# A change to a kernel

A Trainium2 kernel in Tile for eight cores. Each change is traced through the code before it is run; then its result is given, and at the end why.

## The inputs

From the reference program:

~~~python
D_MODEL = 1024
BATCH = 1
SEQ = 128
DEPTH = 1
DEC_BATCH = 1
DEC_SEQ = 2048
PAST_LEN = 128
GRID_W = 64
D_MIX = D_MODEL
D_RNN = D_MIX // 2
D_HY = D_MIX - D_RNN
N_RNN_HEADS = 8
RNN_HEAD_DIM = D_RNN // N_RNN_HEADS
RG_CONV_W = 4
RG_C = 8.0
HY_CONV_W = 3
HY_ORDER = 2
HY_BANDS = 16
HY_EMB = 1 + 2 * HY_BANDS
HY_FH = 64
HY_DECAY_TARGET = 1e-2
HY_DECAY_PCT_SHORT = 0.3
HY_DECAY_PCT_LONG = 1.5
D_FF = ((8 * D_MODEL // 3 + 127) // 128) * 128
FFN_CONV_W = 3
D_IN = 2 * D_RNN + 3 * D_HY
N_MOD = 6
EPS = 1e-6
kernel_name = 'hymba_rglru_hyena_prefix_dit_step'
~~~

The reference program's inputs, by name, type and shape, before any split over the cores:

~~~text
x_prompt: bfloat16 [1, 128, 1024]
x_sample: bfloat16 [1, 2048, 1024]
state_rglru: bfloat16 [1, 1, 2, 512]
c: bfloat16 [1, 1024]
c_ctx: bfloat16 [1024]
w_ada: bfloat16 [1, 1024, 6144]
b_ada: bfloat16 [1, 6144]
g_norm1: bfloat16 [1, 1024]
g_norm2: bfloat16 [1, 1024]
w_in: bfloat16 [1, 1024, 2560]
rg_conv_w: bfloat16 [1, 4, 512]
rg_conv_b: bfloat16 [1, 512]
rg_gate_w: bfloat16 [1, 2, 2, 8, 64, 64]
rg_gate_b: bfloat16 [1, 2, 2, 512]
rg_a: bfloat16 [1, 2, 512]
hy_conv_w: bfloat16 [1, 3, 1536]
hy_conv_b: bfloat16 [1, 1536]
hf_w1: bfloat16 [1, 33, 64]
hf_b1: bfloat16 [1, 64]
hf_w2: bfloat16 [1, 64, 64]
hf_b2: bfloat16 [1, 64]
hf_w3: bfloat16 [1, 64, 2048]
hf_freq: bfloat16 [1, 2, 64]
hy_bias: bfloat16 [1, 2, 512]
g_rnn_out: bfloat16 [1, 512]
g_hy_out: bfloat16 [1, 512]
w_out: bfloat16 [1, 1024, 1024]
w_up: bfloat16 [1, 1024, 5632]
ffn_conv_w: bfloat16 [1, 3, 3, 2816]
ffn_conv_b: bfloat16 [1, 2816]
w_down: bfloat16 [1, 2816, 1024]
g_final: bfloat16 [1024]
~~~

## The kernel

This version passes the check below. Parts that the changes do not touch are left out, as marked.

~~~python
import math
import numpy as np
import ml_dtypes
import concourse.bass as bass
import concourse.tile as tile
from concourse.libnrt import PhysicalAddress, logical_to_physical_core_id
from concourse.kernels.custom_comms.operand import get_peer_info
from concourse import mybir
BF = mybir.dt.bfloat16
F32 = mybir.dt.float32
AF = mybir.ActivationFunctionType
OP = mybir.AluOpType
GROUPS = [list(range(8))]
MESH = ("core_a", "core_b", "hbm")
D = 1024
L = 2048
LP = 128
FF = 2816
NF = 22
T = 272
EPS = 1e-6
MAGIC = 12582912.0
def input_shard_spec():
    return {
        "w_ada": (None, None, MESH),
        "b_ada": (None, MESH),
        "rg_gate_w": (None, None, None, MESH, None, None),
        "rg_conv_w": (None, None, MESH),
        "rg_conv_b": (None, MESH),
        "rg_gate_b": (None, None, None, MESH),
        "rg_a": (None, None, MESH),
        "state_rglru": (None, None, None, MESH),
        "hy_bias": (None, None, MESH),
    }
def _bf(x):
    return np.ascontiguousarray(x).astype(ml_dtypes.bfloat16)
# ... lines 37 to 57 left out
def _feat(pos, n):
    t = (pos / max(n - 1, 1)).astype(np.float32)
    om = (2.0 * math.pi * pos / n).astype(np.float32)
    bands = np.linspace(1e-4, 15, 16, dtype=np.float32)
    ang = om[:, None] * bands[None, :]
    ft = np.concatenate([t[:, None], np.cos(ang), np.sin(ang)], -1).astype(np.float32)
    hi = ft.astype(ml_dtypes.bfloat16).astype(np.float32)
    lo = ft - hi
    return np.concatenate([hi, lo], 1).T
def _feat_tables():
    b = np.arange(129)
    top = np.concatenate([16 * b + a for a in range(8)]).astype(np.float32)
    bot = np.concatenate([16 * b + a for a in range(8, 16)]).astype(np.float32)
    pr = np.arange(129).astype(np.float32)
    ft = np.concatenate([_feat(top, L), _feat(pr, LP)], 1)
    fb = np.concatenate([_feat(bot, L), _feat(pr, LP)], 1)
    return _bf(np.concatenate([ft, fb], 1))
# ... lines 75 to 89 left out
def kernel(tc, ins, outs):
    nc = tc.nc
    out_p, out_s, out_st = outs[0], outs[1], outs[2]
    V, S, PE, G, SY = nc.vector, nc.scalar, nc.tensor, nc.gpsimd, nc.sync
# ... lines 94 to 102 left out
    def mkpool(nm, side=None):
        P = tc.tile_pool(name=nm, bufs=1, **({"side": side} if side else {}))
        return P, P.__enter__()
# ... lines 106 to 111 left out
    PS = tc.tile_pool(name="ps", bufs=1, space=bass.MemoryType.PSUM)
    ps = PS.__enter__()
    psum = lambda shape=(128, 1024), dt=F32, name="ps": ps.tile(list(shape), dt, tag="ps", name=name, bufs=3)
    def psr(shape=(128, 512), dt=F32, name="psr"):
        return ps.tile(list(shape), dt, tag="psr", name=name, bufs=2)
    rows = p0.tile([128, 128], BF, name="rows")
    rowb = p0.tile([32, 128], BF, name="rowb")
    rowc = p0.tile([32, 128], BF, name="rowc")
    gw = p0.tile([128, 2, 128], BF, name="gw")
    w2b = pm.tile([128, 128], BF, name="w2b")
    w3 = p0.tile([128, 2, 2, 2, 64], BF, name="w3")
# ... lines 123 to 128 left out
    epsc = p0.tile([128, 1], F32, name="epsc")
    V.memset(epsc[:], EPS)
    tab = p0.tile([128, 2560], BF, name="tab")
    F1P, F1N = tab[:, 0:256], tab[:, 256:512]
    C16, S16, NS16 = tab[:, 512:640], tab[:, 640:768], tab[:, 768:896]
    CS, NSC = tab[:, 512:768], tab[:, 768:1024]
    TWFC, TWFS = tab[:, 1024:1152], tab[:, 1152:1280]
    TWIC, TWIS = tab[:, 1280:1408], tab[:, 1408:1536]
    GC, GS = tab[:, 1536:1664], tab[:, 1664:1792]
    NCS, NC16, NGC = tab[:, 1792:2048], tab[:, 1792:1920], tab[:, 2048:2176]
    IDN, ONES, BLK = tab[:, 2176:2304], tab[:, 2304:2432], tab[:, 2432:2560]
    wada = pm.tile([128, 8, 768], BF, name="wada")
    xo = pm.tile([128, 3, D], BF, name="xo")
    feat = pm.tile([66, 2322], BF, name="feat")
    w1s = pm.tile([66, 64], BF, name="w1s")
    dec = pm.tile([128, 34, 64], BF, name="dec")
    win = pin.tile([128, 8, 2560], BF, name="win")
    mask = p0.tile([128, 2], F32, name="mask")
    hyb = p0.tile([128, 3, 64], BF, name="hyb")
    hbias = p0.tile([1, 2, 64], BF, name="hbias")
    wo = pwo.tile([128, 8, D], BF, name="wo")
# ... lines 150 to 154 left out
    S.dma_start(out=rowc[0:8, :], in_=r8(ins["c"][0, :]))
    S.dma_start(out=rowc[8:16, :], in_=r8(ins["c_ctx"][:]))
# ... lines 157 to 161 left out
    G.dma_start(out=rowc[16:22, :], in_=r8(ins["b_ada"][0, :]))
    G.dma_start(out=rowc[22:30, :], in_=r8(ins["g_norm1"][0, :]))
    G.dma_start(out=row2(15, 16), in_=dup(ins["hf_b1"][:, :], 1))
    G.dma_start(out=row2(16, 17), in_=dup(ins["hf_b2"][:, :], 1))
    G.dma_start(out=row2(17, 19), in_=dup(ins["hf_freq"][0], 2))
    G.dma_start(out=row2(0, 4), in_=dup(ins["rg_conv_w"][0], 4))
    G.dma_start(out=row2(4, 5), in_=dup(ins["rg_conv_b"][:, :], 1))
    G.dma_start(out=row2(5, 7), in_=ins["rg_gate_b"][0].rearrange("h g c -> g h c"))
    G.dma_start(out=row2(7, 8), in_=ins["rg_a"][0:1])
    G.dma_start(out=row2(8, 9), in_=ins["state_rglru"][0, 0:1])
# ... lines 172 to 179 left out
    cols = p0.tile([128, 128], F32, name="cols")
    colb = p0.tile([128, 32], F32, name="colb")
    cb0 = p0.tile([128, 32], F32, name="cb0")
    sil = p0.tile([128, 8, 2], BF, name="sil")
    with tc.high_priority():
# ... lines 185 to 188 left out
        modl = p0.tile([128, 6, 2], F32, name="modl")
# ... lines 190 to 195 left out
        moda = p0.tile([128, 8, 12], F32, name="moda")
# ... lines 197 to 212 left out
    xoT = p0.tile([128, 8, T], BF, name="xoT")
# ... lines 214 to 220 left out
    for s in range(8):
        sq = pin.tile([128, T], BF, name="sq", bufs=3)
# ... lines 223 to 227 left out
    r0 = pin.tile([128, T], BF, name="r0")
    S.activation(r0[:], pq[:, 0:T], AF.Abs_reciprocal_sqrt, bias=epsc[:], scale=1.0 / D)
    xh0 = pin.tile([128, 8, T], BF, name="xh0")
    for s in range(8):
        V.tensor_tensor(xh0[:, s, :], xoT[:, s, :], r0[:], OP.mult)
    s1 = p0.tile([128, 8, 2], F32, name="s1")
    s2 = p0.tile([128, 8, 2], F32, name="s2")
    xn0 = xh0
    SEG = [(0, 256, 0), (256, 16, 1)]
# ... lines 237 to 244 left out
    kern = pj.tile([128, 2, 2, 8, 16, 8], BF, name="kern")
    kernp = pj.tile([128, 2, 2, 64], BF, name="kernp")
    def kern_part(half, ac):
        pk = psum((128, 8, 128))
        for a8 in range(8):
            a = ac * 8 + a8
            if half == 0:
                ph, off = a, 0
            elif a == 0:
                ph, off = 0, 1
            else:
                ph, off = 16 - a, 0
            c0 = (ph % 8) * 129 + off
            PE.matmul(pk[:, a8, :], sn2[:, c0:c0 + 128],
                      w3[:, half, ph // 8].rearrange("p o c -> p (o c)"), start=True, stop=True)
        for o in range(2):
            V.tensor_tensor(
                kern[:, o, half, :, ac * 8:ac * 8 + 8, :].rearrange("p g a c -> p a g c"),
                pk[:, :, o * 64:o * 64 + 64].rearrange("p a (g c) -> p a g c", c=8),
                dec[:, half * 16 + ac * 8:half * 16 + ac * 8 + 8, :].rearrange("p a (g c) -> p a g c", c=8),
                OP.mult)
    def kern_bias():
        for o in range(2):
            V.tensor_tensor(kern[0:1, o, 0, :, 0, :], kern[0:1, o, 0, :, 0, :],
                            hbias[0:1, o, :].rearrange("p (g c) -> p g c", c=8), OP.add)
        pk = psr((128, 2, 128))
        for half in range(2):
            PE.matmul(pk[:, half, :], sn2[:, 1032 + half:1032 + half + 128],
                      w3[:, half, 0].rearrange("p o c -> p (o c)"), start=True, stop=True)
        for o in range(2):
            V.tensor_tensor(kernp[:, o], pk[:, :, o * 64:o * 64 + 64], dec[:, 32:34, :], OP.mult)
            V.tensor_tensor(kernp[0:1, o, 0, :], kernp[0:1, o, 0, :], hbias[0:1, o, :], OP.add)
    def bt(nm, shape):
        return pf.tile(shape, BF, name=nm, tag=nm, bufs=3 if nm in ("fA", "fB", "fX") else 2)
    def twiddle(src, cr, sr):
        A = bt("fA", [128, 4, 2, 128])
        B = bt("fB", [128, 4, 2, 128])
        cb = cr.unsqueeze(1).to_broadcast([128, 8, 128])
        sb = sr.unsqueeze(1).to_broadcast([128, 8, 128])
        sv = src.rearrange("p g r f -> p (g r) f")
        V.tensor_tensor(A[:].rearrange("p g r f -> p (g r) f"), sv, cb, OP.mult)
        V.tensor_tensor(B[:].rearrange("p g r f -> p (g r) f"), sv, sb, OP.mult)
        return A, B
    def accum(out, terms):
        for j, (l, r) in enumerate(terms):
            PE.matmul(out, l, r, start=(j == 0), stop=(j == len(terms) - 1))
    def evac(px):
        X = bt("fX", [128, 4, 2, 128])
        S.copy(X[:].rearrange("p g r f -> p (g r f)"), px[:])
        return X
    def stage2(AB):
        A, B = AB
        Z = bt("fZ", [128, 2, 4, 128])
        V.tensor_tensor(Z[:, 0], A[:, :, 0, :], B[:, :, 1, :], OP.add)
        V.tensor_tensor(Z[:, 1], A[:, :, 1, :], B[:, :, 0, :], OP.subtract)
        p2 = psum((128, 2, 512))
        zr = Z[:, 0].rearrange("p g f -> p (g f)")
        zi = Z[:, 1].rearrange("p g f -> p (g f)")
        accum(p2[:, 0, :], [(C16, zr), (S16, zi)])
        accum(p2[:, 1, :], [(C16, zi), (NS16, zr)])
        return p2
    khat = pj.tile([128, 2, 2, 2, 512], BF, name="khat")
    khp = pj.tile([64, 2, 2, 128], BF, name="khp")
    snds = [(pm if j < 2 else pj).tile([128, 8, T], BF, name="snd%d" % j) for j in range(3)]
    rr = [pj.tile([128, 8, T], BF, name="rr%d" % j) for j in range(3)]
    V.memset(snds[2][64:128], 0.0)
    XL = 2 + L + 16
    PR = XL + 2
    xq = pj.tile([128, PR + LP + 2], BF, name="xq")
    hyB = pj.tile([64, PR + LP + 2], BF, name="hyB")
    hyA = pj.tile([128, PR + LP + 2], BF, name="hyA")
    for z in (xq, hyA, hyB):
        G.memset(z[:, 0:2], 0.0)
        G.memset(z[:, 2 + L:PR], 0.0)
        G.memset(z[:, PR + LP:PR + LP + 2], 0.0)
    def proj(m, dst, half, ps_=None):
        pp = (ps_ or psum)((128, 512))
        for k in range(8):
            PE.matmul(pp[:, 0:T], win[:, k, m * 128:m * 128 + 128], xn0[:, k, :], start=(k == 0), stop=(k == 7))
        j = m % 4
        S.copy(dst[64 * half:64 * half + 64, 2 * j, :], pp[0:64, 0:T])
        (S.copy if m >= 8 else V.tensor_copy)(dst[64 * half:64 * half + 64, 2 * j + 1, :], pp[64:128, 0:T])
    dcv = pj.tile([128, 5, 128], BF, name="dcv")
    dha = pj.tile([128, 3, 128], BF, name="dha")
    dhb = pj.tile([64, 3, 64], BF, name="dhb")
    sumw = pj.tile([128, 2, 128], BF, name="sumw")
    spt = p0.tile([128, 4], F32, name="spt")
    hgb = p0.tile([128, 2], F32, name="hgb")
    def small_consts():
        V.memset(dcv[:], 0.0)
        V.memset(sumw[:], 0.0)
        lo, hi = slice(0, 64), slice(64, 128)
        for k in range(4):
            V.tensor_scalar(dcv[lo, k, lo], IDN[lo, lo], colb[lo, k:k + 1], None, OP.mult)
            V.tensor_scalar(dcv[hi, 4 - k, hi], IDN[hi, hi], colb[hi, k:k + 1], None, OP.mult)
        for k in range(3):
            V.tensor_scalar(dha[:, k, :], IDN, colb[:, 9 + k:10 + k], None, OP.mult)
            V.tensor_scalar(dhb[:, k, :], IDN[lo, lo], colb[lo, 12 + k:13 + k], None, OP.mult)
        V.tensor_copy(sumw[lo, 0, hi], IDN[lo, lo])
        V.tensor_copy(sumw[hi, 1, hi], IDN[hi, hi])
    def softplus_consts():
        V.tensor_copy(colb[:, 30:31], sn2[:, NP - 1:NP])
        V.tensor_scalar(spt[:, 0:1], colb[:, 7:8], -1.0, 0.0, OP.mult, OP.max)
        V.scalar_tensor_tensor(spt[:, 3:4], colb[:, 30:31], 0.0, colb[:, 7:8], OP.mult, OP.add)
        S.activation(spt[:, 1:2], spt[:, 3:4], AF.Abs)
        S.activation(spt[:, 1:2], spt[:, 1:2], AF.Exp, scale=-1.0)
        S.activation(spt[:, 1:2], spt[:, 1:2], AF.Ln, bias=1.0)
        V.tensor_tensor(spt[:, 2:3], spt[:, 0:1], spt[:, 1:2], OP.add)
        V.tensor_scalar(spt[:, 0:1], spt[:, 2:3], 4.0, None, OP.mult)
        V.tensor_scalar(spt[:, 1:2], spt[:, 2:3], -4.0, None, OP.mult)
        V.tensor_scalar(hgb[:], colb[:, 5:7], 0.5, None, OP.mult)
    rv = lambda j, p0_, p1_: rr[j][p0_:p1_, :, 0:256]
    rpv = lambda j, p0_, p1_: rr[j][p0_:p1_, :, 256:272]
    t3 = lambda ap, n: ap.rearrange("p (r t) -> p r t", t=n)
    CCX = tc.collective(replica_groups=GROUPS, shared_outs=[r[:] for r in rr], sems=3)
    ccx = CCX.__enter__()
    def exch(j):
        ccx.remote_dma_broadcast_einops(rr[j][:], snds[j][:], remote_sem=ccx.sems[j], rearrange="R p S c -> S p R c")
        ccx.wait_inc(ccx.sems[j], 16, acquire=[rr[j][:]])
    NP = 1161
    sn = pm.tile([128, NP], BF, name="sn")
    sn2 = pm.tile([128, NP], BF, name="sn2")
    frb = p0.tile([128, 4], F32, name="frb")
    pt = psr((128, 32), BF)
    PE.transpose(pt[:], rowb[:], IDN[0:32, 0:32])
    zz = p0.tile([128, 1], F32, name="zz")
    V.tensor_scalar(zz[:], s1[:, 0, 0:1], 0.0, None, OP.mult)
    V.tensor_scalar(colb[:], pt[:], zz[:], None, OP.add)
    V.tensor_scalar(frb[:, 0:2], colb[:, 17:19], 1.0 / (2 * math.pi), None, OP.mult)
    V.tensor_tensor(frb[:, 2:4], frb[:, 0:2], colb[:, 15:17], OP.mult)
    def mlp_layer(lay):
# ... lines 376 to 385 left out
        for ch in range(3):
            cs = slice(387 * ch, 387 * ch + 387)
            v = pm.tile([128, 387], F32, name="mlpv", bufs=2)
            t = pm.tile([128, 387], F32, name="mlpt", bufs=1)
            S.activation(v[:], pzs[ch][:], AF.Identity, scale=frb[:, lay:lay + 1], bias=frb[:, 2 + lay:3 + lay])
            V.tensor_scalar(t[:], v[:], MAGIC, MAGIC, OP.add, OP.subtract)
            V.tensor_tensor(v[:], v[:], t[:], OP.subtract)
            S.activation((sn if lay == 0 else sn2)[:, cs], v[:], AF.Sin, scale=6.283185)
    mlp_layer(0)
    for m in range(4):
        proj(m, snds[0], 0)
    for m in range(4):
        proj(4 + m, snds[0], 1)
    exch(0)
    G.tensor_copy(t3(xq[0:64, 2:2 + L], 256), rv(0, 0, 64))
    G.tensor_copy(t3(xq[0:64, PR:PR + LP], 16), rpv(0, 0, 64))
    G.tensor_copy(xq[64:128, 2:2 + L], xq[0:64, 2:2 + L][:, ::-1])
    G.tensor_copy(xq[64:128, PR:PR + LP], xq[0:64, PR:PR + LP][:, ::-1])
    V.tensor_copy(win[64:65, 0, 2048:2049], snds[0][64:65, 7, 0:1])
    SY.dma_start(out=win[:, :, 2048:2560], in_=wiv[:, :, 2048:2560])
    SY.dma_start(out=tab[:, 0:2176], in_=tab_d[:, 0:2176])
    SY.dma_start(out=hyb[:], in_=ins["hy_conv_b"].rearrange("x (g c) -> x g c", g=3)[:, :, bass.ds(pid * 64, 64)]
                 .to_broadcast([128, 3, 64]))
# ... lines 409 to 413 left out
    for h in range(2):
        SY.dma_start(out=wo[64 * h:64 * h + 64],
                     in_=ins["w_out"][0, 512 * (1 - h):512 * (1 - h) + 512, :].rearrange("(s p) d -> p s d", p=64))
    cwr = p0.tile([128, 2, 128], BF, name="cwr")
# ... lines 418 to 421 left out
    cwc = p0.tile([128, 256], F32, name="cwc")
# ... lines 423 to 427 left out
    softplus_consts()
    small_consts()
    for m in range(4):
        proj(8 + m, snds[1], 0)
    kern_part(0, 0)
    kern_part(0, 1)
    for m in range(4):
        proj(12 + m, snds[1], 1)
    exch(1)
    kern_part(1, 0)
    kern_part(1, 1)
    kern_bias()
    PM.__exit__(None, None, None)
    snd = pj.tile([128, 8, T], BF, name="snd")
    sts = p0.tile([128, 1], F32, name="sts")
    PD, pd = mkpool("pd", "right")
    sp4, nsp4 = spt[:, 0:1], spt[:, 1:2]
    NT = L + LP
    MS = tc.manual_schedule(engines={mybir.EngineType.PE, mybir.EngineType.Activation, mybir.EngineType.DVE,
                                     mybir.EngineType.Pool})
    MS.__enter__()
    free_at = {"P": 1.0, "A": 1.0, "D": 3.0, "G": 3.0}
    done_at = {"xq": 0.0, "ex0": 0.0, "ex1": 4.0, "wo": 0.0}
    depth = {"psum": 3, "psr": 2, "fA": 3, "fB": 3, "fX": 3, "fZ": 2}
    allocs = {k: [] for k in depth}
    def merge(threads):
        live = []
        for prio, g in threads:
            live.append([prio, 0.0, next(g), g])
        while live:
            best = []
            for th in live:
                prio, ready, (eng, dur, need), g = th
                t = max(ready, free_at[eng])
                ok = True
                for ev in need.get("dep", ()):
                    if ev not in done_at:
                        ok = False
                        break
                    t = max(t, done_at[ev] + 0.1)
                for tag in need.get("alloc", "").split():
                    a = allocs[tag]
                    if len(a) >= depth[tag]:
                        r = a[len(a) - depth[tag]][0]
                        if r is None:
                            ok = False
                        else:
                            t = max(t, r + 0.1)
                if ok:
                    best.append((t, prio, th))
            assert best, [(th[0], th[2]) for th in live]
            tmin = min(b[0] for b in best)
            t, prio, th = min((b for b in best if b[0] <= tmin + slack), key=lambda b: (b[1], b[0]))
            eng, dur, need = th[2]
            free_at[eng] = t + dur
            th[1] = t + dur + 0.2
            for tag in need.get("alloc", "").split():
                need[tag] = [None]
                allocs[tag].append(need[tag])
            for sl in need.get("free", ()):
                sl[0] = t + dur
            if "done" in need:
                done_at[need["done"]] = t + dur
            try:
                th[2] = next(th[3])
            except StopIteration:
                live.remove(th)
    def list_slots(al):
        return [al[2][t] for t in al[2]["alloc"].split()]
    def on(eng, dur, **need):
        return (eng, dur, need)
    def g_twiddle(X, xs, cr, sr):
        sv = X[:].rearrange("p g r f -> p (g r) f")
        res = []
        for nm, row in (("fA", cr), ("fB", sr)):
            al = on("D", 0.6, alloc=nm, free=[xs] if res else [])
            yield al
            T_ = bt(nm, [128, 4, 2, 128])
            V.tensor_tensor(T_[:].rearrange("p g r f -> p (g r) f"), sv,
                            row.unsqueeze(1).to_broadcast([128, 8, 128]), OP.mult)
            res += [T_, al[2][nm]]
        return res
    def g_forward(mm, dep):
        al = on("P", 1.0, alloc="psum", dep=dep)
        yield al
        px = psum((128, 1024))
# ... lines 514 to 516 left out
        X = evac(px)
        A, sa, B, sb = yield from g_twiddle(X, xa[2]["fX"], TWFC, TWFS)
        za = on("D", 0.34, alloc="fZ")
        yield za
        Z = bt("fZ", [128, 2, 4, 128])
        V.tensor_tensor(Z[:, 0], A[:, :, 0, :], B[:, :, 1, :], OP.add)
        yield on("D", 0.34, free=[sa, sb])
        V.tensor_tensor(Z[:, 1], A[:, :, 1, :], B[:, :, 0, :], OP.subtract)
# ... lines 525 to 532 left out
    def t_kern(o):
        for c in range(2):
            def mm(px):
                for g4 in range(4):
                    g = c * 4 + g4
                    PE.matmul(px[:, g4 * 256:g4 * 256 + 256], kern[:, o, 0, g].rearrange("p a c -> p (a c)"),
                              F1P, start=True, stop=False)
                    PE.matmul(px[:, g4 * 256:g4 * 256 + 256], kern[:, o, 1, g].rearrange("p a c -> p (a c)"),
                              F1N, start=False, stop=True)
            p2, al = yield from g_forward(mm, ())
            yield on("A", 0.9, free=[al], done="kh%d%d" % (o, c))
            S.copy(khat[:, o, c].rearrange("p r n -> p (r n)"), p2[:].rearrange("p r n -> p (r n)"))
    def t_kernp():
        for o in range(2):
            al = on("P", 0.25, alloc="psr")
            yield al
            pp = psr((64, 256))
            PE.matmul(pp[:], kernp[:, o, 0, :], F1P, start=True, stop=False)
            PE.matmul(pp[:], kernp[:, o, 1, :], F1N, start=False, stop=True)
            yield on("D", 0.33, free=list_slots(al), done="khp%d" % o)
            V.tensor_copy(khp[:, o].rearrange("p r n -> p (r n)"), pp[:])
    pools = {}
    def t_proj2():
        for m in range(4):
            al = on("P", 0.9, alloc="psum")
            yield al
            pp = psum((128, 512))
            for k in range(8):
                PE.matmul(pp[:, 0:T], win[:, k, (16 + m) * 128:(16 + m) * 128 + 128], xn0[:, k, :],
                          start=(k == 0), stop=(k == 7))
            yield on("A", 0.6, free=list_slots(al))
            S.copy(snds[2][0:64, 2 * m, :], pp[0:64, 0:T])
            S.copy(snds[2][0:64, 2 * m + 1, :], pp[64:128, 0:T])
        yield on("G", 1.5)
        exch(2)
        CCX.__exit__(None, None, None)
        PIN.__exit__(None, None, None)
        PWU = tc.tile_pool(name="pwu", bufs=1)
        pwu = PWU.__enter__()
        wupg = pwu.tile([128, 8, FF], BF, name="wupg")
        wupv = ins["w_up"][0].rearrange("(k p) n -> p k n", p=128)
        pools.update(PWU=PWU, wupg=wupg, wupv=wupv)
        G.tensor_copy(wupg[0:1, :, 0:1], rr[2][0:1, :, 0:1])
        for k in range(0, 8, 2):
            SY.dma_start(out=wupg[:, k:k + 2, :], in_=wupv[:, k:k + 2, FF:2 * FF])
        yield on("G", 3.0, done="ex2")
    xc = pd.tile([128, NT], BF, name="xc")
    av = pd.tile([128, NT], F32, name="av")
    bv = pd.tile([128, NT], F32, name="bv")
    tq = pd.tile([128, NT], F32, name="tq")
    hh = xc
    CH = [(0, 512), (512, 512), (1024, 512), (1536, 512), (2048, 128)]
    vP = pd.tile([128, 8, 16, 8], BF, name="vP")
    x1P = pd.tile([128, 8, 16, 8], BF, name="x1P")
    x2P = pd.tile([128, 8, 16, 8], BF, name="x2P")
    vp = pd.tile([128, 3, 64], BF, name="vp")
    zP0 = pd.tile([128, 8, 16, 8], BF, name="zP0")
    hp32 = pd.tile([128, LP], F32, name="hp32")
# ... lines 591 to 593 left out
    def ctap(out, src, wts, base, step):
        for k in range(3):
            PE.matmul(out, src[:, base + k:base + k + 127 * step + 1:step], wts[:, k, :], start=(k == 0), stop=(k == 2))
    def t_v():
        yield on("D", 0.7, dep=("ex1",), done="hyA")
        V.tensor_copy(t3(hyA[:, 2:2 + L], 256), rv(1, 0, 128))
        V.tensor_copy(t3(hyA[:, PR:PR + LP], 16), rpv(1, 0, 128))
        for a8 in range(2):
            al = on("P", 1.7, alloc="psum")
            yield al
            pa1 = psum()
            for q in range(8):
                ctap(pa1[:, q * 128:q * 128 + 128], hyA, dha, 1 + a8 * 8 + q, 16)
            for j, dst in enumerate((vP, x1P)):
                src = pa1[:].rearrange("p (a c) -> p a c", c=128)[:, :, 64 * j:64 * j + 64]
                yield on("D", 0.6, free=list_slots(al) if j else [], done="vx%d%d" % (a8, j))
                V.tensor_tensor(dst[:, :, a8 * 8:a8 * 8 + 8, :].rearrange("p g a c -> p a g c"),
                                src.rearrange("p a (g c) -> p a g c", c=8), hybb(j), OP.add)
    def t_x2():
        yield on("D", 0.7, dep=("ex2",), done="hyB")
        V.tensor_copy(t3(hyB[:, 2:2 + L], 256), rv(2, 0, 64))
        V.tensor_copy(t3(hyB[:, PR:PR + LP], 16), rpv(2, 0, 64))
        for a8 in range(2):
            al = on("P", 0.9, alloc="psr")
            yield al
            pa1 = psr()
            for q in range(8):
                ctap(pa1[:, q * 64:q * 64 + 64], hyB, dhb, 1 + a8 * 8 + q, 16)
            yield on("D", 0.35, free=list_slots(al), done="x2%d" % a8)
            V.tensor_tensor(x2P[:, :, a8 * 8:a8 * 8 + 8, :].rearrange("p g a c -> p a g c"),
                            pa1[:].rearrange("p (a g c) -> p a g c", g=8, c=8), hybb(2), OP.add)
    def t_prompt():
        al = on("P", 0.2, alloc="psr", dep=("hyA",))
        yield al
        pp = psr()
        ctap(pp[:, 0:128], hyA, dha, PR - 1, 1)
        yield on("D", 0.14, free=list_slots(al))
        V.tensor_tensor(vp[:, 0:2].rearrange("p j c -> p (j c)"), pp[:, 0:128],
                        hyb[:, 0:2].rearrange("p j c -> p (j c)"), OP.add)
        al = on("P", 0.2, alloc="psr", dep=("hyB",))
        yield al
        pp = psr()
        ctap(pp[:, 0:64], hyB, dhb, PR - 1, 1)
        yield on("D", 0.07, free=list_slots(al))
        V.tensor_tensor(vp[:, 2], pp[:, 0:64], hyb[:, 2], OP.add)
        curp = vp[:, 0, :]
        for o in range(2):
            al = on("P", 0.15, alloc="psr", dep=("khp%d" % o,))
            yield al
            ppp = psr((64, 256))
            PE.matmul(ppp[:], curp, F1P, start=True, stop=True)
            Xp = bt("Xp", [64, 2, 128])
            yield on("A", 0.27, free=list_slots(al))
            S.copy(Xp[:].rearrange("p r n -> p (r n)"), ppp[:])
            Ap, Bp, Yp = bt("ppA", [64, 2, 128]), bt("ppB", [64, 2, 128]), bt("ppY", [64, 2, 128])
            yield on("D", 0.6)
            V.tensor_tensor(Ap[:], Xp[:], khp[:, o, 0].unsqueeze(1).to_broadcast([64, 2, 128]), OP.mult)
            V.tensor_tensor(Bp[:], Xp[:], khp[:, o, 1].unsqueeze(1).to_broadcast([64, 2, 128]), OP.mult)
            V.tensor_tensor(Yp[:, 0], Ap[:, 0], Bp[:, 1], OP.subtract)
            V.tensor_tensor(Yp[:, 1], Ap[:, 1], Bp[:, 0], OP.add)
            al = on("P", 0.15, alloc="psr")
            yield al
            ptp = psr((128, 2, 64), BF)
            for r in range(2):
                PE.transpose(ptp[:, r, :], Yp[:, r, :], IDN[0:64, 0:64])
            Wp = bt("ppW", [128, 2, 64])
            yield on("A", 0.16, free=list_slots(al))
            S.copy(Wp[:], ptp[:])
            al = on("P", 0.1, alloc="psr")
            yield al
            pqp = psr((128, 64))
            PE.matmul(pqp[:], GC, Wp[:, 0, :], start=True, stop=False)
            PE.matmul(pqp[:], GS, Wp[:, 1, :], start=False, stop=True)
            zp = pd.tile([128, 64], BF, name="zp%d" % o)
            yield on("D", 0.07, free=list_slots(al))
            V.scalar_tensor_tensor(zp[:], pqp[:], 16.0, vp[:, 1 + o, :], OP.mult, OP.mult)
            curp = zp[:]
        al = on("P", 0.1, alloc="psr")
        yield al
        ptp = psr((64, 128), BF)
        PE.transpose(ptp[:], curp, IDN)
        yield on("D", 0.14, free=list_slots(al))
        V.tensor_copy(snd[0:64, :, 256:272], ptp[:].rearrange("p (s t) -> p s t", t=16))
    def t_conv(c):
        cs = slice(c * 4, c * 4 + 4)
        for o, (src, nv, mul) in enumerate(((vP, zP0[:], x1P), (zP0, cur_g, x2P))):
            v2 = lambda t: t[:].rearrange("p g r n -> p (g r n)").rearrange("p (r n) -> p r n", r=2)
            def mm(px):
                for g4 in range(4):
                    PE.matmul(px[:, g4 * 256:g4 * 256 + 256], src[:, c * 4 + g4].rearrange("p a c -> p (a c)"), F1P,
                              start=True, stop=True)
            p2, al = yield from g_forward(mm, ("vx00", "vx10") if o == 0 else ())
            xa = on("A", 0.9, alloc="fX", free=[al])
            yield xa
            X2 = v2(bt("fX", [128, 4, 2, 128]))
            S.copy(X2, p2[:])
            AB = []
            for r, nm in enumerate(("fA", "fB")):
                al = on("D", 0.6, alloc=nm, dep=("kh%d%d" % (o, c),), free=[xa[2]["fX"]] if r else [])
                yield al
                T_ = v2(bt(nm, [128, 4, 2, 128]))
                V.tensor_tensor(T_, X2, khat[:, o, c, r].unsqueeze(1).to_broadcast([128, 2, 512]), OP.mult)
                AB += [T_, al[2][nm]]
            A, sa, B, sb = AB
            al = on("P", 2.1, alloc="psum", free=[sa, sb])
            yield al
            p3 = psum((128, 4, 2, 128))
            for g4 in range(4):
                gs = slice(g4 * 128, g4 * 128 + 128)
                accum(p3[:, g4].rearrange("p r n -> p (r n)"),
                      [(A[:, 0, gs], CS), (A[:, 1, gs], NSC), (B[:, 1, gs], NCS), (B[:, 0, gs], NSC)])
            xa = on("A", 0.9, alloc="fX", free=[al[2]["psum"]])
            yield xa
            X3 = evac(p3)
            A, sa, B, sb = yield from g_twiddle(X3, xa[2]["fX"], TWIC, TWIS)
            al = on("P", 1.0, alloc="psum", free=[sa, sb])
            yield al
            p4 = psum((128, 512))
            accum(p4[:].rearrange("p (g n) -> p g n", g=4),
                  [(GC, A[:, :, 0, :]), (GS, A[:, :, 1, :]), (NGC, B[:, :, 1, :]), (GS, B[:, :, 0, :])])
            dep = ("vx01", "vx11") if o == 0 else ("x20", "x21")
            yield on("D", 0.6, free=list_slots(al), dep=dep, done="z%d%d" % (o, c))
            V.tensor_tensor(nv[:, cs], p4[:].rearrange("p (g a c) -> p g a c", a=16, c=8), mul[:, cs], OP.mult)
    def t_back():
        for a8 in range(2):
            al = on("P", 0.5, alloc="psum", dep=("z10", "z11"))
            yield al
            pz = psum((64, 8, 128), BF)
            for q in range(8):
                PE.transpose(pz[:, q, :], cur[:, a8 * 8 + q, :], IDN)
            dst = snd[0:64, :, 0:256].rearrange("p s (b a) -> p s b a", a=16)[:, :, :, a8 * 8:a8 * 8 + 8]
            yield on("D" if a8 else "A", 0.9, free=list_slots(al))
            (V.tensor_copy if a8 else S.copy)(dst, pz[:].rearrange("p q (s b) -> p s b q", s=8))
    tis = {}
    def t_gate(i):
        t0, n = CH[i]
        sl = slice(t0, t0 + n)
        base = t0 if t0 < L else PR - 2
        f = n / 512.0
        al = on("P", 1.2 * f, alloc="psr", dep=("xc%d" % (i - 1) if i else "xq",))
        yield al
        pc = psr()
        for k in range(5):
            PE.matmul(pc[:, 0:n], dcv[:, k, :], xq[:, base + k:base + k + n], start=(k == 0), stop=(k == 4))
        yield on("A", 0.57 * f + 0.05, free=list_slots(al), done="xc%d" % i)
        S.activation(xc[:, sl], pc[:, 0:n], AF.Identity, bias=colb[:, 4:5])
        al = on("P", 0.5 * f, alloc="psum")
        yield al
        pg = psum((128, 2, 512))
        for q in range(2):
            PE.matmul(pg[:, q, 0:n], gw[:, q, :], xc[:, sl], start=True, stop=True)
        dep = []
        if i >= 1:
            dep.append("bv%d" % (i - 1))
        if i >= 2:
            dep.append("tq%d" % (i - 2))
        yield on("A", 0.57 * f + (0.05 if i else 1.3), dep=dep)
        tr = pd.tile([128, 512], F32, name="tr", bufs=2)
        ti = pd.tile([128, 512], F32, name="ti", bufs=1)
        S.activation(ti[:, 0:n], pg[:, 1, 0:n], AF.Tanh, bias=hgb[:, 1:2], scale=0.5)
        yield on("A", 0.57 * f + 0.05, free=list_slots(al), done="ti%d" % i)
        S.activation(tr[:, 0:n], pg[:, 0, 0:n], AF.Tanh, bias=hgb[:, 0:1], scale=0.5)
        tis[i] = (tr, ti)
        yield on("A", 0.7 * f, done="av%d" % i)
        S.activation(av[:, sl], tr[:, 0:n], AF.Exp, bias=nsp4, scale=nsp4)
        yield on("A", 0.7 * f, done="g%d" % i)
        S.activation(tq[:, sl], tr[:, 0:n], AF.Tanh, bias=sp4, scale=sp4)
    def t_bv(i):
        t0, n = CH[i]
        sl = slice(t0, t0 + n)
        yield on("D", 0.6 * n / 512.0, dep=("ti%d" % i,), done="bv%d" % i)
        tr, ti = tis[i]
        V.scalar_tensor_tensor(bv[:, sl], ti[:, 0:n], 1.0, xc[:, sl], OP.add, OP.mult)
    def t_sq(i):
        t0, n = CH[i]
        sl = slice(t0, t0 + n)
        yield on("G", 1.25 * n / 512.0, dep=("g%d" % i,))
        tr, ti = tis[i]
        G.tensor_tensor(tr[:, 0:n], av[:, sl], av[:, sl], OP.mult)
        yield on("D", 0.6 * n / 512.0, done="tq%d" % i)
        V.scalar_tensor_tensor(tq[:, sl], tr[:, 0:n], 1.0, tq[:, sl], OP.add, OP.mult)
    def t_root():
        for h, (u0, u1) in enumerate(((0, 1024), (1024, NT))):
            yield on("A", 1.1 if h else 2.3, done="sq%d" % h, dep=tuple("tq%d" % q for q in range(5)))
            S.activation(tq[:, u0:u1], tq[:, u0:u1], AF.Sqrt, scale=0.25)
        yield on("A", 3.3, done="gelu")
        S.activation(rr[0][64:128], rr[0][64:128], AF.Gelu_apprx_tanh)
    def t_scan():
        for q, (u0, u1) in enumerate(((0, 512), (512, 1024), (1024, 1536), (1536, 2048), (2048, NT))):
            yield on("G", 1.25 * (u1 - u0) / 512.0, dep=("sq%d" % (q // 2 if q < 4 else 1),), done="b%d" % q)
            G.tensor_tensor(bv[:, u0:u1], bv[:, u0:u1], tq[:, u0:u1], OP.mult)
    def t_rnn():
        yield on("D", 2.3, dep=("b1",))
        V.tensor_tensor_scan(hh[:, 0:1024], av[:, 0:1024], bv[:, 0:1024], colb[:, 8:9], OP.mult, OP.add)
        V.tensor_copy(colb[:, 31:32], hh[:, 1023:1024])
        yield on("D", 2.3, dep=("b3",))
        V.tensor_tensor_scan(hh[:, 1024:L], av[:, 1024:L], bv[:, 1024:L], colb[:, 31:32], OP.mult, OP.add)
        yield on("D", 0.5, dep=("b4",))
        V.tensor_tensor_scan(hp32[:], av[:, L:NT], bv[:, L:NT], 0.0, OP.mult, OP.add)
        V.tensor_copy(hh[:, L:NT], hp32[:])
        V.tensor_copy(sts[:], hp32[:, LP - 1:LP])
        for (t0, n) in CH:
            f = n / 512.0
            al = on("P", 0.5 * f, alloc="psr")
            yield al
            ph = psr()
            rev = hh[:, L - t0 - n:L - t0] if t0 < L else hh[:, L:NT]
            PE.matmul(ph[:, 0:n], sumw[:, 0, :], hh[:, t0:t0 + n], start=True, stop=False)
            PE.matmul(ph[:, 0:n], sumw[:, 1, :], rev[:, ::-1], start=False, stop=True)
            yield on("D", 0.6 * f, free=list_slots(al), dep=("gelu",))
            if t0 < L:
                sl = (slice(64, 128), slice(t0 // 256, t0 // 256 + 2), slice(0, 256))
                V.tensor_tensor(snd[sl], ph[64:128, :].rearrange("p (s t) -> p s t", t=256), rr[0][sl], OP.mult)
            else:
                sl = (slice(64, 128), slice(0, 8), slice(256, 272))
                V.tensor_tensor(snd[sl], ph[64:128, 0:128].rearrange("p (s t) -> p s t", t=16), rr[0][sl], OP.mult)
    def t_wo():
        for j in range(2):
            al = on("P", 0.1, alloc="psr", dep=("wo",))
            yield al
            pt = psr((128, 128), BF)
            PE.transpose(pt[:], cwr[:, j, :], IDN)
            yield on("D", 0.14, free=list_slots(al))
            V.tensor_copy(cwc[:, j * 128:j * 128 + 128], pt[:])
        al = on("P", 0.1, alloc="psr")
        yield al
        pt = psr((128, 128), BF)
        PE.transpose(pt[:], rows[:], IDN)
        yield on("D", 0.14, free=list_slots(al))
        V.tensor_copy(cols[:], pt[:])
        for s_ in range(8):
            for h in range(2):
                yield on("G", 1.25)
                w = wo[:, s_, 512 * h:512 * h + 512]
                G.tensor_tensor(w, w, cols[:, 40 + s_:41 + s_].to_broadcast([128, 512]), OP.mult)
    names = ("kern0", "kern1", "kernp", "v", "x2", "proj2", "conv0", "conv1", "prompt", "back", "scan", "rnn",
             "wo", "root", "gate0", "gate1", "gate2", "gate3", "gate4", "bv0", "bv1", "bv2", "bv3", "bv4",
             "sq0", "sq1", "sq2", "sq3", "sq4")
    threads = (t_kern(0), t_kern(1), t_kernp(), t_v(), t_x2(), t_proj2(), t_conv(0), t_conv(1), t_prompt(),
               t_back(), t_scan(), t_rnn(), t_wo(), t_root(), t_gate(0), t_gate(1), t_gate(2), t_gate(3), t_gate(4),
               t_bv(0), t_bv(1), t_bv(2), t_bv(3), t_bv(4), t_sq(0), t_sq(1), t_sq(2), t_sq(3), t_sq(4))
    order = {'kern0': -5.49, 'kern1': 9.56, 'kernp': 1.05, 'v': 5.34, 'x2': 8.93, 'proj2': 8.82, 'conv0': -0.77, 'conv1': 0.16, 'prompt': 8.8, 'back': 2.91, 'scan': 6.92, 'rnn': 6.05, 'wo': 9.32, 'root': -0.89, 'gate0': 0.05, 'bv0': 7.2, 'sq0': 11.46, 'gate1': -7.06, 'bv1': 0.52, 'sq1': 4.07, 'gate2': 0.15, 'bv2': 8.97, 'sq2': 8.87, 'gate3': 10.63, 'bv3': 0.64, 'sq3': 2.56, 'gate4': 8.49, 'bv4': 4.57, 'sq4': 1.97}
    slack = 0.0
    merge([(order[nm], t) for nm, t in zip(names, threads)])
    PWU, wupg, wupv = pools["PWU"], pools["wupg"], pools["wupv"]
    print("MODEL", free_at, done_at)
    dum = p0.tile([64, 1], F32, name="dum")
    S.activation(dum[:], snd[0:64, 0, 0:1], AF.Abs_reciprocal_sqrt, bias=epsc[0:64])
    MS.__exit__(None, None, None)
    PD.__exit__(None, None, None)
    PF.__exit__(None, None, None)
    PS.__exit__(None, None, None)
    PS = tc.tile_pool(name="ps2", bufs=8, space=bass.MemoryType.PSUM)
    ps = PS.__enter__()
    psum = lambda shape=(128, 512), dt=F32, name="ps": ps.tile(list(shape), dt, tag="ps", name=name)
    rcv = p0.tile([128, 8, T], BF, name="rcv")
    stb = p0.tile([128, 1], BF, name="stb")
    V.tensor_copy(stb[:], sts[:])
    sta = p0.tile([128, 8, 1], BF, name="sta")
# ... lines 853 to 858 left out
    for h in range(2):
        SY.dma_start(out=out_st[0, 0, h, :].rearrange("(r p) -> p r", p=64), in_=sta[64 * h:64 * h + 64, :, 0],
                     allow_slow_non_contiguous=True)
    PJ.__exit__(None, None, None)
    PEP = tc.tile_pool(name="pe", bufs=1, side="right")
    pe = PEP.__enter__()
    PE2 = tc.tile_pool(name="pe2", bufs=1, side="right")
    pe2 = PE2.__enter__()
    PWA = tc.tile_pool(name="pwa", bufs=1, side="right")
    pwa = PWA.__enter__()
    wupa = pwa.tile([128, 8, FF], BF, name="wupa")
    V.tensor_copy(wupa[0:1, :, 0:1], rcv[0:1, :, 0:1])
    for k in range(0, 8, 2):
        SY.dma_start(out=wupa[:, k:k + 2, :], in_=wupv[:, k:k + 2, 0:FF])
    gb = pe2.tile([128, NF, 6, 66], BF, name="gb")
    gp = pe2.tile([128, NF, 18], BF, name="gp")
    G.memset(gb[:, :, :, 0:66:65], 0.0)
    def rstd(psrc, n, scale):
        r = pe.tile([128, T], F32, name="rstd", tag="rstd", bufs=2)
        S.activation(r[:, 0:n], psrc, AF.Abs_reciprocal_sqrt, bias=epsc[:], scale=scale)
        return r
    pq = psum((128, 512))
    for s in range(8):
        sq = pe.tile([128, T], BF, name="sq", bufs=3)
# ... lines 883 to 887 left out
    r1 = pe.tile([128, T], BF, name="r1")
    S.activation(r1[:], pq[:, 0:T], AF.Abs_reciprocal_sqrt, bias=epsc[:], scale=1.0 / 512)
    on = pe2.tile([128, 8, T], BF, name="on", tag="hbuf")
    for s in range(8):
        V.tensor_tensor(on[:, s, :], rcv[:, s, :], r1[:], OP.mult)
    x1 = pe.tile([128, 8, T], F32, name="x1")
    pq2 = psum((128, 512), name="pq2")
    for d in range(8):
        po = psum((128, 512))
        for s in range(8):
            PE.matmul(po[:, 0:T], wo[:, s, d * 128:d * 128 + 128], on[:, s, :], start=(s == 0), stop=(s == 7))
        for (c0, n, v) in SEG:
            V.scalar_tensor_tensor(x1[:, d, c0:c0 + n], po[:, c0:c0 + n], gt1[:, d, v:v + 1],
                                   xoT[:, d, c0:c0 + n], OP.mult, OP.add)
        sq = pe.tile([128, T], BF, name="sq", bufs=3)
        S.activation(sq[:], x1[:, d, :], AF.Square)
        PE.matmul(pq2[:, 0:T], ONES, sq[:], start=(d == 0), stop=(d == 7))
    r2 = rstd(pq2[:, 0:T], T, 1.0 / D)
    V.tensor_scalar(s2[:], sc2, 1.0, None, OP.add)
    V.tensor_tensor(s2[:], s2[:], cols[:, 24:32].unsqueeze(2).to_broadcast([128, 8, 2]), OP.mult)
    xn = pe2.tile([128, 8, T], BF, name="xn")
    for d in range(8):
        xh = pe2.tile([128, T], BF, name="xh", bufs=3)
        V.tensor_tensor(xh[:], x1[:, d, :], r2[:], OP.mult)
        for (c0, n, v) in SEG:
# ... lines 913 to 915 left out
            else:
                V.tensor_scalar(xn[:, d, c0:c0 + n], xh[:, c0:c0 + n], s2[:, d, v:v + 1],
                                sh2[:, d, v:v + 1], OP.mult, OP.add)
    def build_diag(dst, i, eng):
        for tp in range(9):
            cw = cwc[:, tp * 22 + i:tp * 22 + i + 1]
            if eng is S:
                S.activation(dst[:, tp, :], IDN, AF.Copy, scale=cw)
            else:
                eng.tensor_scalar(dst[:, tp, :], IDN, cw, None, OP.mult)
    wod = wo[:].rearrange("p s (t c) -> p (s t) c", c=128)
    NDV = 12
    NPRE = 7
    NH0 = 5
    HP = [(0, NH0), (NH0, NF)]
    eds = [pe2.tile([128, 2, u1 - u0, 65], BF, name="ed%d" % q) for q, (u0, u1) in enumerate(HP)]
    hals = [pe2.tile([128, 2, u1 - u0, 65], BF, name="hal%d" % q) for q, (u0, u1) in enumerate(HP)]
    for j in range(NPRE):
        build_diag(wod[:, 9 * j:9 * j + 9, :], NDV + j, V)
    CCH = tc.collective(replica_groups=GROUPS, shared_outs=[h[:] for h in hals], sems=2, stream="halo")
    cch = CCH.__enter__()
    def gate(i):
        pg = psum((128, 512))
        for k in range(8):
            PE.matmul(pg[:, 0:T], wupg[:, k, i * 128:i * 128 + 128], xn[:, k, :], start=(k == 0), stop=(k == 7))
        S.copy(gb[:, i, 1:5, 1:65], pg[:, 0:256].rearrange("p (r c) -> p r c", c=64))
        S.copy(gp[:, i, 1:17], pg[:, 256:272])
# ... lines 943 to 958 left out
    def halo_in(q):
        u0, u1 = HP[q]
        hal = hals[q]
        V.tensor_scalar(gb[:, u0:u1, 0, 1:65], hal[:, 0, :, 0:64], mask[:, 0:1], None, OP.mult)
        V.tensor_scalar(gb[:, u0:u1, 5, 1:65], hal[:, 1, :, 0:64], mask[:, 1:2], None, OP.mult)
        V.tensor_scalar(gp[:, u0:u1, 0:1], hal[:, 0, :, 64:65], mask[:, 0:1], None, OP.mult)
        V.tensor_scalar(gp[:, u0:u1, 17:18], hal[:, 1, :, 64:65], mask[:, 1:2], None, OP.mult)
# ... lines 966 to 969 left out
    for j in range(NPRE, NF - NDV):
        dgt = pe2.tile([128, 9, 128], BF, name="dgt%d" % j)
# ... lines 972 to 979 left out
    PWD = tc.tile_pool(name="pwd", bufs=1)
    pwd = PWD.__enter__()
    wdn = pwd.tile([128, NF, D], BF, name="wdn")
# ... lines 983 to 986 left out
    ab = pe.tile([128, NF, T], BF, name="ab")
    hb = ab
    def up(i):
        pa2 = psum((128, 512))
        for k in range(8):
            PE.matmul(pa2[:, 0:T], wupa[:, k, i * 128:i * 128 + 128], xn[:, k, :], start=(k == 0), stop=(k == 7))
        S.copy(ab[:, i, :], pa2[:, 0:T])
    def gelu_mul(src, i, eng):
        gl = pe.tile([128, T], BF, name="gl", bufs=3)
        S.activation(gl[:], src, AF.Gelu_apprx_tanh, bias=cols[:, 64 + i:65 + i])
        eng.tensor_tensor(hb[:, i, :], gl[:], ab[:, i, :], OP.mult)
    def dve_conv(i):
        acc = pe.tile([128, T], F32, name="cacc", bufs=3)
        cw = lambda tp: cwc[:, tp * 22 + i:tp * 22 + i + 1]
        a3 = acc[:, 0:256].rearrange("p (r c) -> p r c", c=64)
        S.activation(a3, gb[:, i, 1:5, 1:65], AF.Copy, scale=cw(4))
        S.activation(acc[:, 256:272], gp[:, i, 1:17], AF.Copy, scale=cw(4))
        for tp in (0, 1, 2, 3, 5, 6, 7, 8):
            ky, kx = tp // 3, tp % 3
            V.scalar_tensor_tensor(a3, gb[:, i, ky:ky + 4, kx:kx + 64], cw(tp), a3, OP.mult, OP.add)
            if ky == 1:
                V.scalar_tensor_tensor(acc[:, 256:272], gp[:, i, kx:kx + 16], cw(tp), acc[:, 256:272], OP.mult, OP.add)
        gelu_mul(acc[:], i, G)
# ... lines 1010 to 1033 left out
    PG = tc.tile_pool(name="pg", bufs=1, side="right")
    pgp = PG.__enter__()
    gfin = pgp.tile([128, D], BF, name="gfin")
    SY.dma_start(out=gfin[:], in_=ins["g_final"][:].unsqueeze(0).to_broadcast([128, D]))
    PARTS = [(0, 128), (128, 80), (208, 64)]
    gas = [pgp.tile([n, 8, D], BF, name="ga%d" % q) for q, (c0, n) in enumerate(PARTS)]
    os3 = out_s[0].rearrange("(r t) f -> t r f", t=256)
    op3 = out_p[0].rearrange("(r t) f -> t r f", t=16)
    def phys(arm, r):
        return PhysicalAddress.from_phys(
            logical_to_physical_core_id(arm.logical - arm.logical % 8 + r, arm.node_id_4), node_id=arm.node_id_4)
    IORD = list(range(NDV, NF)) + list(range(NDV))
    with tc.collective(replica_groups=GROUPS, shared_outs=[g[:] for g in gas], sems=3, stream="gather") as cc:
        def part_begin(q):
            n = PARTS[q][1]
            pq3 = psum((128, 1), name="pqd%d" % q)
            pt = psum((128, 8, 128), BF, name="ptd%d" % q)
            return pq3, pt, []
        def down(q, st, ds):
# ... lines 1053 to 1055 left out
            for d in ds:
# ... lines 1057 to 1059 left out
                xb = pe.tile([128, 128], BF, name="xb", bufs=4)
# ... lines 1061 to 1063 left out
                sq = pe.tile([128, 128], BF, name="sqd", bufs=4)
# ... lines 1065 to 1068 left out
        def turn(q, st):
            n = PARTS[q][1]
            pq3, pt, pend = st
            d, xb, sq = pend.pop(0)
            PE.transpose(pt[0:n, d, :], xb[:, 0:n], IDN)
            PE.matmul(pq3[0:n, :], sq[:, 0:n], ONES[:, 0:1], start=(d == 0), stop=(d == 7))
        def send(q, st):
# ... lines 1076 to 1079 left out
            r3 = pe.tile([128, 1], F32, name="r3", bufs=2)
            S.activation(r3[0:m], pq3[0:m, :], AF.Abs_reciprocal_sqrt, bias=epsc[0:m], scale=1.0 / D)
            yr = pe.tile([128, D], BF, name="yr", bufs=3)
# ... lines 1083 to 1113 left out
    for P in (PG, PEP, PWD, PS, PWO, P0):
        P.__exit__(None, None, None)
~~~

## The check

Each version is built for the chip and then run in the instruction-level simulator with its race detector on. The run must end, and the outputs must be finite and agree with the reference within bounds. A version can fail by a data race, a semaphore race, a deadlock, NaN or inf, wrong values, a read of memory that it has not written, or a refusal by the build. The simulator fills memory that was never written with NaN and refuses most reads of bytes that still belong to an earlier tile. Tile gives a tile its slot at its first write; tiles of one tag take their slots in the order in which the code first writes them, while other ready work may be reordered; a deadlock over slots is found when the kernel is built.

## Change 1, to the kernel above

~~~diff
--- before.py
+++ after.py
@@ -396,6 +396,8 @@
         proj(m, snds[0], 0)
     for m in range(4):
         proj(4 + m, snds[0], 1)
+    MG = tc.manual_schedule(engines={mybir.EngineType.Pool})
+    MG.__enter__()
     exch(0)
     G.tensor_copy(t3(xq[0:64, 2:2 + L], 256), rv(0, 0, 64))
     G.tensor_copy(t3(xq[0:64, PR:PR + LP], 16), rpv(0, 0, 64))
@@ -434,6 +436,7 @@
     for m in range(4):
         proj(12 + m, snds[1], 1)
     exch(1)
+    MG.__exit__(None, None, None)
     kern_part(1, 0)
     kern_part(1, 1)
     kern_bias()
@@ -446,8 +449,8 @@
     MS = tc.manual_schedule(engines={mybir.EngineType.PE, mybir.EngineType.Activation, mybir.EngineType.DVE,
                                      mybir.EngineType.Pool})
     MS.__enter__()
-    free_at = {"P": 1.0, "A": 1.0, "D": 3.0, "G": 3.0}
-    done_at = {"xq": 0.0, "ex0": 0.0, "ex1": 4.0, "wo": 0.0}
+    free_at = {"P": 0.0, "A": 0.0, "D": 0.5, "G": 1.0}
+    done_at = {"xq": 0.0, "ex0": 0.0, "ex1": 1.8, "wo": 0.0}
     depth = {"psum": 3, "psr": 2, "fA": 3, "fB": 3, "fX": 3, "fZ": 2}
     allocs = {k: [] for k in depth}
     def merge(threads):
@@ -610,9 +613,9 @@
                 V.tensor_tensor(dst[:, :, a8 * 8:a8 * 8 + 8, :].rearrange("p g a c -> p a g c"),
                                 src.rearrange("p a (g c) -> p a g c", c=8), hybb(j), OP.add)
     def t_x2():
-        yield on("D", 0.7, dep=("ex2",), done="hyB")
-        V.tensor_copy(t3(hyB[:, 2:2 + L], 256), rv(2, 0, 64))
-        V.tensor_copy(t3(hyB[:, PR:PR + LP], 16), rpv(2, 0, 64))
+        yield on("G", 2.1, dep=("ex2",), done="hyB")
+        G.tensor_copy(t3(hyB[:, 2:2 + L], 256), rv(2, 0, 64))
+        G.tensor_copy(t3(hyB[:, PR:PR + LP], 16), rpv(2, 0, 64))
         for a8 in range(2):
             al = on("P", 0.9, alloc="psr")
             yield al
@@ -770,8 +773,9 @@
         yield on("G", 1.25 * n / 512.0, dep=("g%d" % i,))
         tr, ti = tis[i]
         G.tensor_tensor(tr[:, 0:n], av[:, sl], av[:, sl], OP.mult)
-        yield on("D", 0.6 * n / 512.0, done="tq%d" % i)
-        V.scalar_tensor_tensor(tq[:, sl], tr[:, 0:n], 1.0, tq[:, sl], OP.add, OP.mult)
+        eng, nce = ("D", V) if i % 2 else ("G", G)
+        yield on(eng, (0.6 if i % 2 else 1.25) * n / 512.0, done="tq%d" % i)
+        nce.scalar_tensor_tensor(tq[:, sl], tr[:, 0:n], 1.0, tq[:, sl], OP.add, OP.mult)
     def t_root():
         for h, (u0, u1) in enumerate(((0, 1024), (1024, NT))):
             yield on("A", 1.1 if h else 2.3, done="sq%d" % h, dep=tuple("tq%d" % q for q in range(5)))
@@ -823,8 +827,12 @@
         V.tensor_copy(cols[:], pt[:])
         for s_ in range(8):
             for h in range(2):
+                w = wo[:, s_, 512 * h:512 * h + 512]
+                if s_ % 2 == 1 and h == 1:
+                    yield on("A", 0.6)
+                    S.activation(w, w, AF.Copy, scale=cols[:, 40 + s_:41 + s_])
+                    continue
                 yield on("G", 1.25)
-                w = wo[:, s_, 512 * h:512 * h + 512]
                 G.tensor_tensor(w, w, cols[:, 40 + s_:41 + s_].to_broadcast([128, 512]), OP.mult)
     names = ("kern0", "kern1", "kernp", "v", "x2", "proj2", "conv0", "conv1", "prompt", "back", "scan", "rnn",
              "wo", "root", "gate0", "gate1", "gate2", "gate3", "gate4", "bv0", "bv1", "bv2", "bv3", "bv4",
@@ -832,7 +840,7 @@
     threads = (t_kern(0), t_kern(1), t_kernp(), t_v(), t_x2(), t_proj2(), t_conv(0), t_conv(1), t_prompt(),
                t_back(), t_scan(), t_rnn(), t_wo(), t_root(), t_gate(0), t_gate(1), t_gate(2), t_gate(3), t_gate(4),
                t_bv(0), t_bv(1), t_bv(2), t_bv(3), t_bv(4), t_sq(0), t_sq(1), t_sq(2), t_sq(3), t_sq(4))
-    order = {'kern0': -5.49, 'kern1': 9.56, 'kernp': 1.05, 'v': 5.34, 'x2': 8.93, 'proj2': 8.82, 'conv0': -0.77, 'conv1': 0.16, 'prompt': 8.8, 'back': 2.91, 'scan': 6.92, 'rnn': 6.05, 'wo': 9.32, 'root': -0.89, 'gate0': 0.05, 'bv0': 7.2, 'sq0': 11.46, 'gate1': -7.06, 'bv1': 0.52, 'sq1': 4.07, 'gate2': 0.15, 'bv2': 8.97, 'sq2': 8.87, 'gate3': 10.63, 'bv3': 0.64, 'sq3': 2.56, 'gate4': 8.49, 'bv4': 4.57, 'sq4': 1.97}
+    order = {'kern0': 1.53, 'kern1': 5.63, 'kernp': 3.74, 'v': 1.74, 'x2': 8.14, 'proj2': 4.62, 'conv0': 1.68, 'conv1': 2.35, 'prompt': 5.8, 'back': 9.33, 'scan': 3.97, 'rnn': 2.58, 'wo': 8.05, 'root': 4.34, 'gate0': 1.23, 'bv0': 2.22, 'sq0': 3.58, 'gate1': 4.45, 'bv1': 4.79, 'sq1': 6.69, 'gate2': 6.32, 'bv2': 8.69, 'sq2': 0.06, 'gate3': 8.24, 'bv3': 2.16, 'sq3': 7.54, 'gate4': 8.01, 'bv4': 7.18, 'sq4': 4.94}
     slack = 0.0
     merge([(order[nm], t) for nm, t in zip(names, threads)])
     PWU, wupg, wupv = pools["PWU"], pools["wupg"], pools["wupv"]
~~~

### Trace

1. The hunks, in order.
 - A `manual_schedule` of Pool only, `MG`, opens before `exch(0)` and closes after `exch(1)`.
 - `free_at` and `done_at["ex1"]` get other starting numbers, which are model times only.
 - `t_x2`: the two copies from `rr[2]` into `hyB` move from DVE to Pool.
 - `t_sq`: the second step, on `tr` and `tq`, goes to Pool for i = 0, 2, 4 and stays on DVE for 1 and 3.
 - `t_wo`: four of the sixteen scalings of `wo` (s_ = 1, 3, 5, 7 with h = 1) go to ACT.
 - `order` gets other priorities. No shape, tag or `bufs` changes.

2. `MG`. Does fixing Pool's order make it wait for something behind it? The printed Pool work inside is `exch(0)`, two copies out of `rr[0]`, two reversed copies inside `xq`, then `exch(1)`. `exch(0)` needs `snds[0]`, written by the eight `proj` calls above it on PE, ACT and DVE. `exch(1)` needs `snds[1]`, from proj 8 to 15, which read `win` columns 1024:2048 and `xn0`. The `kern_part` calls in between use `sn2`, `w3` and `dec`, not `xq` or `rr`. So nothing that feeds `exch(1)` printed here needs Pool work behind it. On all cores the waits are met in the order sems[0], sems[1], sems[2], each for 16 on its own semaphore, so the cores cannot cross. Lines 409 to 413, 418 to 421 and 423 to 427 are left out; any Pool instruction there is not visible. `MG` is closed before `MS` opens, so the two do not nest.

3. Copies inside `xq`. The third copy reads `xq[0:64]` and writes `xq[64:128]`, with the first on the same engine. The Trainium skill's GPSIMD page warns that consecutive Pool instructions are no barrier between the eight cores when one reads partitions that another core wrote. Is that exposed by the fixed order? The pair is read after write on one tile, which Tile tracks and gives its wait; `MG` fixes order and the text shows nothing that drops dependencies. The same kind of window already wraps PE, ACT, DVE and Pool in `MS`, where DVE reads its own results back to back (`hp32` into `hh`). Closed on that tracking.

4. `merge` and emission. A picked entry sets `done_at` and then `next(th[3])` emits the code behind that yield at once. So everything behind a declared dependency is emitted after its producer, and the emission is one total order for all four engines. A dependency that points backwards in it cannot form a cycle. What remains is which true dependencies are not declared, and whether a tile's slot is asked for before its earlier holder's last reader.

5. `t_x2` on Pool. `dep=("ex2",)` is satisfied only after proj2's last entry, and `exch(2)` was emitted one entry before that. Pool therefore reads `rr[2]` behind its own `wait_inc(..., acquire=[rr[2]])`. Partitions 0:64 go to partitions 0:64 of `hyB`, both SBUF. Readers are `ctap` calls in `t_x2`, in the same thread after the copies, and in `t_prompt`, with `dep=("hyB",)`. The zero edges come from the earlier `G.memset`s. Nothing is left unordered.

6. `t_sq` trips. i = 0: Pool writes `tr[:, 0:512]` = av², then `G.scalar_tensor_tensor(tq[:, 0:512], tr, 1.0, tq, add, mult)`. i = 1: the second step is on `V`, columns 512:1024. i = 4: Pool, n = 128, columns 2048:2176. The arithmetic is the same, (tr+1)·tq, in place element for element. Pool to Pool on `tr` stays within each core's own partitions. Is it legal on Pool? All operands are fp32 in SBUF, the scalar is an immediate, and no PSUM is touched. Of the memories, the Trainium skill forbids Pool only PSUM; it does not say whether this instruction is accepted there. `scalar_tensor_tensor` is otherwise printed only on `V`, so this stays a risk.

7. Slots of `tr` (bufs 2) and `ti` (bufs 1). Gate 2's `tr` takes gate 0's slot; its entry depends on `tq0`, whose code, now on Pool, is emitted when `tq0` is marked done. Gate 4 depends on `tq2` and `bv3`. Gate 3 depends on `tq1`, still DVE, and `bv2`. `ti` is read only by `t_bv`, covered by `bv%d`. These hold whichever engine runs the step.

8. Undeclared order. `t_scan` multiplies `bv` by `tq` with a dependency on `sq` alone. Are all of bv0 to bv4 emitted first? sq0 needs tq0 to tq4; tq4 needs g4, and gate 4 needs bv3, gate 3 bv2, and so on down, so bv0 to bv3 are safe. bv4 is not implied: it hangs on `ti4` only. If b4 came before bv4, it would read unwritten `bv` columns 2048:2176. Between `ti4` and b4 come exp and tanh on ACT, two Pool steps of sq4, both roots (2.3 and 1.1), and b0 to b3 at 1.25 each on Pool, about 9 in model time. bv4 needs one DVE slot of 0.15 in that span. With slack 0 the earliest start wins, and priority only breaks ties; bv4 at 7.18 loses ties to the conv, kern, `v`, prompt and rnn entries. DVE would have to be booked without a gap by those for the whole span. The conv chains alternate with PE and ACT, so gaps are expected, though the full model run is not done here.

9. Does `assert best` trip under the new priorities? The ring asks that the third-last holder be freed. Gates hold `psum` while waiting for `bv(i-1)` and `tq(i-2)`. Gate 0 (1.23) beats gate 1 (4.45) and gate 2 (6.32) on ties. Gate 4 (8.01) outranks gate 3 (8.24), but asks only after its own psr product and xc4, at least a model unit after gate 3's request. A jam would need gate 3 starved past that and two further holders too. The kern and conv chains hold one psum slot each at a time; `px` is released at an fX entry, and fX, fA and fB have depth 3 for these four users. No jam found, not fully excluded.

10. `t_wo` on ACT. `S.activation(w, w, AF.Copy, scale=cols[:, 41:42])` for s_ = 1, h = 1 covers `wo[:, 1, 512:1024]`; the last is s_ = 7 with `cols[:, 47:48]`. `cols` is fp32 and written earlier in the same thread. `build_diag` uses this very form with an fp32 column scale. Each half is scaled exactly once because of `continue`, and `wo` is read as weights only after `MS`. The Trainium skill says copy is in every activation set, so no table concern.

11. Weighing. The riskiest new accesses are the Pool `scalar_tensor_tensor` on `tq`, ordered by `done="tq%d"` and the dependency list in `t_root`, and the implicit order of bv4 before b4, for which the span in step 8 argues. A build refusal of that Pool instruction would be met first, then a jam in `merge`, then the bv4 order; none is shown. The forecast is a pass.

Verdict before the run: it passes the check (chance of passing: 75 in 100).

### Result

The version was refused by the build.

~~~text
ValueError: I-872: Engine Pool is invalid for TensorScalarPtr instruction. Must be DVE. A scalar_tensor_tensor runs only on the Vector engine (DVE), and the compiler refuses the program. Use nc.vector.scalar_tensor_tensor
~~~

## Trying a fix

Step 6 left this open. I-872's TensorScalarPtr is `nce.scalar_tensor_tensor`, where `nce` is `G` for i = 0, 2, 4. The repair needs a Pool form of (tr + 1)·tq: two `tensor_tensor` calls, an instruction this kernel already gives Pool.

~~~diff
--- before.py
+++ after.py
@@ -774,7 +774,10 @@
         tr, ti = tis[i]
         G.tensor_tensor(tr[:, 0:n], av[:, sl], av[:, sl], OP.mult)
-        eng, nce = ("D", V) if i % 2 else ("G", G)
-        yield on(eng, (0.6 if i % 2 else 1.25) * n / 512.0, done="tq%d" % i)
-        nce.scalar_tensor_tensor(tq[:, sl], tr[:, 0:n], 1.0, tq[:, sl], OP.add, OP.mult)
+        yield on("D" if i % 2 else "G", (0.6 if i % 2 else 2.5) * n / 512.0, done="tq%d" % i)
+        if i % 2:
+            V.scalar_tensor_tensor(tq[:, sl], tr[:, 0:n], 1.0, tq[:, sl], OP.add, OP.mult)
+        else:
+            G.tensor_tensor(tr[:, 0:n], tr[:, 0:n], tq[:, sl], OP.mult)
+            G.tensor_tensor(tq[:, sl], tr[:, 0:n], tq[:, sl], OP.add)
     def t_root():
         for h, (u0, u1) in enumerate(((0, 1024), (1024, NT))):
~~~

Pool now computes tr·tq into `tr` and adds `tq`, in fp32 and in SBUF, equal to (tr + 1)·tq up to rounding. Both calls stand behind one entry, before anything that depends on `tq%d`. The model time of 2.5 reorders `merge`, so a jam in its ring or a late `bv4` could now show, as could a fault the refusal hid in `MG`. Neither is evident, so a pass is likelier. Chance of passing: 77 in 100.

The patched version passed the check.

The run confirms that Pool accepts both `G.tensor_tensor` calls, `OP.add` included, and that no jam or late `bv4` fails this order; it was not run on a chip. The patch cures the fault and keeps i = 0, 2, 4 on Pool, giving up the fused step there. The forecast's "The model time of 2.5 reorders `merge`" says too much: the longer entries may reorder it, and the run does not show whether the order changed.

## Why change 1 failed

The rule that decides comes from the message: `scalar_tensor_tensor` runs only on the Vector engine, whatever the shapes, dtypes and memories of its operands. Before the change, each printed `scalar_tensor_tensor` was called on `V`, and the second step of `t_sq` with it, so no printed line put the rule to the test.

On a chip. The build refuses this version, so no program exists and nothing reaches a chip.

The trace in hindsight. Step 6 went wrong. It asked "Is it legal on Pool?", listed fp32, SBUF and the immediate scalar, and settled for "this stays a risk". Legality was judged by operands and memory ("forbids Pool only PSUM"), while the opcode itself was never shown to exist on Pool. The step had the telling evidence: `scalar_tensor_tensor` is "otherwise printed only on `V`", whereas the printed Pool compute work is `tensor_tensor`, `tensor_copy` and `memset`. Step 11 ranked this refusal first and then wrote "none is shown".

Step 2 says the waits are "met in the order sems[0], sems[1], sems[2]". `wait_inc` with its defaults only declares a count and holds no engine; the accesses to the `acquire` buffers wait. Step 5 stands: Pool's reads of `rr[2]` wait through `acquire=[rr[j][:]]`.

Step 8's link from bv4 to b4 is still undeclared in the patched version, which keeps this `order`. Its pass bears the order out for these priorities and the longer Pool entries; the refused version never ran.

Step 9's "at least a model unit" is a little too large. Gate 3 may ask 0.2 after xc3 ends and gate 4 at the earliest 0.99 after it, so the least gap by the printed durations is about 0.8. The order of the two requests is unchanged.

To carry over. When a change moves an instruction to another engine through a variable such as `nce`, check the opcode itself against that engine, not only the operands' memory and dtype. `scalar_tensor_tensor` must stay on the Vector engine.
